# A change to a kernel

A Trainium2 kernel in raw Bass. Each change is traced through the code before it is run; then its result is given, and at the end why.

## The inputs

From the reference program:

~~~python
D_MODEL = 2048
BATCH = 1
SEQ = 256
DEPTH = 2
CHUNK = 64
N_A_LAYERS = DEPTH // 2
N_B_LAYERS = DEPTH - N_A_LAYERS
D_FF = 4 * D_MODEL
SSM_EXPAND = 2
D_INNER = SSM_EXPAND * D_MODEL
SSM_HEAD_DIM = 64
SSM_HEADS = D_INNER // SSM_HEAD_DIM
SSM_GROUPS = 8
SSM_STATE = 128
SSM_CONV = 4
CONV_DIM = D_INNER + 2 * SSM_GROUPS * SSM_STATE
IN_PROJ_DIM = 2 * D_INNER + 2 * SSM_GROUPS * SSM_STATE + SSM_HEADS
DIFF_HEAD_DIM = 128
DIFF_HEADS = D_MODEL // (2 * DIFF_HEAD_DIM)
DIFF_V_DIM = 2 * DIFF_HEAD_DIM
Q_BLOCK = 128
EPS = 1e-5
kernel_name = "yoco_mamba2_diff_attn_trunk"
_drawn_inputs = setup_inputs
def setup_inputs(seed: int = 0) -> dict:
    key = jax.random.key(seed)
    ks = jax.random.split(key, 26)
    f32 = jnp.float32
    def nrm(k, shape, scale):
        return jax.random.normal(k, shape, f32) * scale
    def gain(k, shape):
        return 1.0 + 0.02 * jax.random.normal(k, shape, f32)
    u = jax.random.uniform(ks[8], (N_A_LAYERS, SSM_HEADS), f32)
    dt0 = jnp.maximum(jnp.exp(u * (math.log(0.1) - math.log(0.001)) + math.log(0.001)), 1e-4)
    dt_bias = dt0 + jnp.log(-jnp.expm1(-dt0))
    a_log = jnp.log(jax.random.uniform(ks[9], (N_A_LAYERS, SSM_HEADS), f32, 1.0, 16.0))
    return {
        "x": jax.random.normal(ks[0], (BATCH, SEQ, D_MODEL), f32),
        "mlp_norm_w": gain(ks[1], (DEPTH, D_MODEL)),
        "w_up": nrm(ks[2], (DEPTH, D_MODEL, D_FF), D_MODEL ** -0.5),
        "w_down": nrm(ks[3], (DEPTH, D_FF, D_MODEL), D_FF ** -0.5),
        "ssm_norm_w": gain(ks[4], (N_A_LAYERS, D_MODEL)),
        "ssm_w_in": nrm(ks[5], (N_A_LAYERS, D_MODEL, IN_PROJ_DIM), D_MODEL ** -0.5),
        "ssm_conv_w": nrm(ks[6], (N_A_LAYERS, SSM_CONV, CONV_DIM), SSM_CONV ** -0.5),
        "ssm_conv_b": nrm(ks[7], (N_A_LAYERS, CONV_DIM), 0.02),
        "ssm_dt_bias": dt_bias,
        "ssm_a_log": a_log,
        "ssm_d": gain(ks[10], (N_A_LAYERS, SSM_HEADS)),
        "ssm_out_norm_w": gain(ks[11], (N_A_LAYERS, D_INNER)),
        "ssm_w_out": nrm(ks[12], (N_A_LAYERS, D_INNER, D_MODEL), D_INNER ** -0.5),
        "kv_norm_w": gain(ks[13], (D_MODEL,)),
        "w_kv": nrm(ks[14], (D_MODEL, 2 * D_MODEL), D_MODEL ** -0.5),
        "k_norm_w": gain(ks[15], (DIFF_HEAD_DIM,)),
        "attn_norm_w": gain(ks[16], (N_B_LAYERS, D_MODEL)),
        "w_q": nrm(ks[17], (N_B_LAYERS, D_MODEL, D_MODEL), D_MODEL ** -0.5),
        "q_norm_w": gain(ks[18], (N_B_LAYERS, DIFF_HEAD_DIM)),
        "lam_q1": nrm(ks[19], (N_B_LAYERS, DIFF_HEAD_DIM), 0.1),
        "lam_k1": nrm(ks[20], (N_B_LAYERS, DIFF_HEAD_DIM), 0.1),
        "lam_q2": nrm(ks[21], (N_B_LAYERS, DIFF_HEAD_DIM), 0.1),
        "lam_k2": nrm(ks[22], (N_B_LAYERS, DIFF_HEAD_DIM), 0.1),
        "subln_w": gain(ks[23], (N_B_LAYERS, DIFF_V_DIM)),
        "w_o": nrm(ks[24], (N_B_LAYERS, D_MODEL, D_MODEL), D_MODEL ** -0.5),
    }
def setup_inputs(seed=0):
    import zlib
    import numpy as np
    out = dict(_drawn_inputs(seed))
    spreads = {}
    factors = {'mlp_norm_w': 2.732,
     'ssm_d': 4.763,
     'ssm_out_norm_w': 3.509,
     'kv_norm_w': 6.789,
     'k_norm_w': 8.0,
     'attn_norm_w': 8.0,
     'q_norm_w': 8.0,
     'lam_k1': 2.73,
     'subln_w': 7.95}
    for name, (base, spread) in spreads.items():
        noise = np.random.default_rng([zlib.crc32(name.encode()), seed]).standard_normal(out[name].shape)
        drawn = base * np.exp(spread * noise) if base else spread * noise
        out[name] = __import__('jax').numpy.asarray(drawn.astype(out[name].dtype))
    for name, factor in factors.items():
        out[name] = (out[name] * factor).astype(out[name].dtype)
    return out
~~~

## The kernel

This version passes the check below. Parts that the changes do not touch are left out, as marked.

~~~python
import math
import numpy as np
import concourse.bass as bass
import concourse.mybir as mybir
from contextlib import ExitStack
F32 = mybir.dt.float32
F32R = mybir.dt.float32r
ALU = mybir.AluOpType
ACT = mybir.ActivationFunctionType
AX = mybir.AxisListType
P = 128
SEQ, D, FF = 256, 2048, 8192
TT = SEQ // P
KT = D // P
NB = 512
INNER, HEADS, HP, GROUPS = 4096, 64, 64, 8
HG = HEADS // GROUPS
GC = INNER // GROUPS
CH = 64
TAPS = 4
CT = (INNER + 2 * GROUPS * P) // P
# ... lines 22 to 66 left out
    first = FRESH_UNITS if c == 0 else UP_UNITS
# ... lines 68 to 88 left out
C_CONV, C_CBIAS, C_NORM = 0, TAPS * CT, (TAPS + 1) * CT
# ... lines 90 to 107 left out
class Chain:
    def __init__(self, eng, sem):
        self.eng, self.sem, self.n, self.base = eng, sem, 0, 0
# ... lines 111 to 114 left out
    def count(self, ins):
        ins.then_inc(self.sem, 1)
        self.n += 1
        return self.n
    def after(self, n):
        self.eng.wait_ge(self.sem, self.base + n)
    def enter(self, i, first, per):
        self.before = self.n
# ... lines 123 to 140 left out
def trunk(nc, x, mlp_norm_w, w_up, w_down, ssm_norm_w, ssm_w_in, ssm_conv_w, ssm_conv_b, ssm_dt_bias,
# ... lines 142 to 144 left out
    with ctx:
        def sb(name, shape, dt=F32):
            return ctx.enter_context(nc.sbuf_tensor(name, shape, dt))
        sems = {}
        def sem(name):
            if name not in sems:
                sems[name] = ctx.enter_context(nc.semaphore(name))
            return sems[name]
# ... lines 153 to 164 left out
        colv = sb("colv", [P, 6, HEADS])
# ... lines 166 to 185 left out
        xraw = view(1024).rearrange("p (t c) -> p t c", t=TT)
        bcx = view(512).rearrange("p (i t) -> p i t", i=2)
        bct = view(512).rearrange("p (i t) -> p i t", i=2)
        cvx = view(1024).rearrange("p (i t) -> p i t", i=4)
        th = view(512).rearrange("p (i t) -> p i t", i=2)
# ... lines 191 to 196 stand in the diff
        cb = view(384)
        lamv = view(4 * P, 0).rearrange("p (n c) -> p n c", n=4)
# ... lines 199 to 230 left out
        channels = (qT.rearrange("p s t -> p (s t)"), s1.rearrange("p s k -> p (s k)"))
        acc = [ctx.enter_context(nc.psum_tensor(f"acc{i}", [P, TT, NB], F32)) for i in range(2)]
# ... lines 233 to 238 stand in the diff
        halves = (acc[0], acc[1])
        form_bank = {"P1": aux[0][:, 0, :], "P5": aux[0][:, 1, :], "P6": aux[1][:, 0, :], "P7": aux[1][:, 1, :],
                     "P2": acc[0][:, 0, :], "P4": acc[0][:, 1, :], "P3": acc[1][:, 0, :]}
# ... lines 242 to 244 left out
        wo_banks = (acc[0], acc[1], aux[1], aux[0])
        out_banks = (acc[0], acc[1], aux[0], aux[1])
        rows_dram = nc.dram_tensor("decay_rows", [HEADS, SEQ], F32).ap()
        conv_w = lambda j, ct: col(par, ct + (C_CONV + j * CT))
        conv_b = lambda ct: col(par, ct + C_CBIAS)
        param = lambda c: col(par, c)
        def to_channels(bank):
            return lambda i, t: bank[:, i // 2, (i % 2) * SEQ + t * P:(i % 2) * SEQ + (t + 1) * P]
        def turned_tile(bank, i):
            return bank[:, i // 2, (i % 2) * SEQ:(i % 2 + 1) * SEQ]
# ... lines 255 to 257 left out
        def squares(ap):
            return ap.rearrange("p (b i) -> p b i", i=32)
        x_banks = (acc[1], aux[0], aux[1], acc[0])
        block = ctx.enter_context(nc.Block())
        @block.sync
        def _(sp):
            x_v = x[0].rearrange("(t p) c -> p t c", p=P)
            def load(pos, off, parts):
                wait(sp, sem("lo_made"), pos.done(off) - RING)
                dst = raw[:, pos.raw_slot(off), :].rearrange("p (c k n) -> p c k n", c=len(parts), k=parts[0].shape[1])
                for c, src in enumerate(parts):
                    sp.dma_start(dst[:, c], src).then_inc(sem(f"raw_in{pos.raw_slot(off)}"), 32 // len(parts))
# ... lines 270 to 287 left out
            def group(g, first=False):
                pos = Pos(IN0, g, PER_GROUP)
                for j in range(4):
                    if first and j == 3:
                        param_rows()
                    load(pos, j, [w_in[:, 4 * j:4 * j + 4, one(g * P + (2 * INNER + i * GROUPS * P), P)] for i in range(2)])
                blocks(pos, 4, w_in, g * GC + INNER, 8)
                blocks(pos, 12, w_in, g * GC, 8)
# ... lines 296 to 301 left out
            def mlp(layer, base, load0):
# ... lines 303 to 309 left out
                def direct_load(n, src):
                    sp.wait_ge(sem("lo_made"), direct[n] + 1)
                    slot = (load0 + n) % RING
                    sp.dma_start(raw[:, slot, :].rearrange("p (k n) -> p k n", k=2), src).then_inc(sem(f"raw_in{slot}"), 32)
# ... lines 314 to 359 left out
        def _(pe):
# ... lines 361 to 371 left out
            def piece(pos, off, ps, ncol, kt, first, last):
                pe.wait_ge(sem("lo_made"), pos.done(off))
# ... lines 374 to 401 left out
            def transposes(dst, src, tiles=4):
                for i in range(tiles):
                    for t in range(TT):
                        tr = pe.transpose(dst(i, t), src(i, t), ident[:, :])
                return tr
            pe.wait_ge(sem("ident_made"), 2)
            pe.wait_ge(sem("norm_in"), 16)
            pe.transpose(acc[0][:, 0, 0:KT], prow[0:KT, 3, :], ident[0:KT, 0:KT]).then_inc(sem("norm_turned"), 1)
            def turn_x(i):
# ... lines 411 to 413 left out
                transposes(to_channels(x_banks[i]), lambda c, t: h[:, t, (4 * i + c) * P:(4 * i + c + 1) * P]).then_inc(sem("x_turned"), 1)
            def dt_product(i):
                pe.wait_ge(sem("lo_made"), 1)
                pe.wait_ge(sem("x_split"), i + 1)
                o = acc[1][0:HEADS, 0, 0:SEQ]
# ... lines 419 to 427 left out
            for i in range(20):
                pe.transpose(acc[1][:, 1, 0:P], ident[:, :], ident[:, :])
# ... lines 430 to 432 left out
            def turn_dt_and_params():
                pe.wait_ge(sem("dtT_made"), 1)
                for t in range(TT):
                    tr = pe.transpose(acc[1][:, 1, t * HEADS:(t + 1) * HEADS], dtT[0:HEADS, t * P:(t + 1) * P], ident[0:HEADS, 0:HEADS])
# ... lines 437 to 439 left out
                c = 0
                for r, n in enumerate(ROWS):
# ... lines 442 to 452 stand in the diff
                        xk = xtok[:, 2 * (k % 2):2 * (k % 2) + 2, t, k // 2, :]
                        for q in range(2):
                            mm = pe.matmul(aux[1][q * CH:(q + 1) * CH, t, c].rearrange("p (j c) -> p j c", j=2),
                                           m0[:, k, t * P + q * CH:t * P + (q + 1) * CH], xk, start=True, stop=True)
                mm.then_inc(sem("y_ready"), 1)
            def decays():
# ... lines 459 to 461 left out
                    pe.matmul(aux[1][0:HEADS, 0, t * P:(t + 1) * P], da[:, t, :], kmat[:, 4, :], start=True, stop=True)
                o = lambda n: aux[1][:, 1, n * HEADS:(n + 1) * HEADS]
# ... lines 464 to 482 stand in the diff
                        piece(pos, j, acc[0], NB, RA + 2 * (j - 4), j == 4, j == 11)
                    else:
                        piece(pos, j, acc[1], NB, RA + 2 * (j - 12), j == 12, j == 19)
                    if j == 1 and first:
                        turn_dt_and_params()
                    if j == 3 and first:
                        rs_over_partitions()
                    if j == 6 and first:
# ... lines 491 to 512 stand in the diff
                    pe.wait_ge(sem("gate_lo"), GROUPS - 2)
                    pe.wait_ge(sem("x_read"), GROUPS)
# ... lines 515 to 526 stand in the diff
                for k in range(2):
                    for t in range(TT):
# ... lines 529 to 597 left out
            def turn_q(r):
                pe.wait_ge(sem("q_normed"), r + 1)
                transposes(to_channels(aux[1]), lambda i, t: kq[:, t, i * P:(i + 1) * P]).then_inc(sem("q_turned"), 1)
# ... lines 601 to 630 left out
            def turn_o(r):
                pe.wait_ge(sem("o_normed"), r + 1)
                transposes(to_channels(aux[0]), lambda i, t: ob[:, t, i * P:(i + 1) * P]).then_inc(sem("o_turned"), 1)
# ... lines 634 to 696 left out
        def _(act_e):
# ... lines 698 to 703 left out
            def hi(pos, off):
                a.wait_ge(sem(f"raw_in{pos.raw_slot(off)}"), pos.turn(off) * 32)
                wait(a, sem("w_used"), pos.done(off) - RING)
                a.activation(whi[:, pos.slot(off), :], raw[:, pos.raw_slot(off), :], ACT.Copy).then_inc(sem("hi_made"), 1)
# ... lines 708 to 713 left out
            a.activation(par[:, N_SSM:N_SSM + KT], acc[0][:, 0, 0:KT], ACT.Copy).then_inc(sem("norm_made"), 1)
# ... lines 715 to 724 left out
            def start(j):
                if j == 0:
                    x_squares(0)
                if j == 1:
                    x_squares(1)
                    a.wait_ge(sem("w_used"), 1)
                    a.activation(dtT[0:HEADS, :], acc[1][0:HEADS, 0, 0:SEQ], ACT.Copy).then_inc(sem("dtT_made"), 1)
# ... lines 732 to 734 left out
                if j == 3:
                    a.wait_ge(sem("dt_abs"), 1)
                    a.activation(dts[:, 2, :], dts[:, 1, :], ACT.Exp, scale=-1.0).then_inc(sem("dt_exp"), 1)
                if j == 4:
                    a.wait_ge(sem("par_turned"), 1)
                    a.activation(par[:, 0:C_NORM], aux[1][:, 0, 0:C_NORM], ACT.Copy, scale=0.5)
                    a.activation(par[:, N_MLP0:N_SUB], aux[1][:, 0, N_MLP0:N_SUB], ACT.Copy).then_inc(sem("par_made"), 1)
                    a.activation(par[:, N_SUB:], aux[1][:, 0, N_SUB:PARAMS], ACT.Copy, scale=1.0 - LAMBDA_INIT).then_inc(sem("par_made"), 1)
# ... lines 743 to 748 left out
                if j == 8:
                    a.wait_ge(sem("decays_ready"), 1)
                    a.activation(rowsb[0:HEADS, :], aux[1][0:HEADS, 0, 0:SEQ], ACT.Copy).then_inc(sem("rows_made"), 1)
                    a.activation(colv[:, 0:4, :].rearrange("p n h -> p (n h)"), aux[1][:, 1, 0:4 * HEADS], ACT.Copy)
                    a.activation(colv[:, 4:6, :].rearrange("p n h -> p (n h)"), aux[1][:, 1, 4 * HEADS:6 * HEADS], ACT.Exp).then_inc(sem("decays_read"), 1)
            def gate_hi(r):
                a.wait_ge(sem("g_channels"), r * 64 + 64)
                for i in range(4):
# ... lines 757 to 778 stand in the diff
                    ins.then_inc(sem("g_normed"), 1)
            def read_x_product(dst, ps, n):
                for t in range(TT):
                    ins = a.activation(dst[:, t, :], ps[:, t, 0:n], ACT.Copy, scale=x_rs[:, t:t + 1])
                return ins
            def group(g, first, second=False):
                pos = Pos(IN0, g, PER_GROUP)
                for j in range(PER_GROUP):
# ... lines 787 to 793 stand in the diff
                        for i in range(2):
                            ct = g + (INNER // P + i * GROUPS)
                            ins = a.activation(bct[:, i, :], bcx[:, i, :], ACT.Identity,
                                               bias=conv_b(ct), scale=conv_w(3, ct))
                        ins.then_inc(sem("bc_tap"), 1)
                    if j == 10:
# ... lines 800 to 802 left out
                        a.activation(th, bct, ACT.Tanh).then_inc(sem("bc_tanh"), 1)
                    if not first:
                        tail(j, g - 1)
                    if j == 14:
                        a.wait_ge(sem("cb_ready"), g + 1)
                        if not first:
                            a.wait_ge(sem("y_ready"), g)
                        a.activation(cb, aux[0][:, 1, 0:3 * P], ACT.Copy).then_inc(sem("cb_read"), 1)
                    if j == 15:
                        if first:
                            a.wait_ge(sem("x_rstd"), 1)
# ... lines 814 to 831 stand in the diff
            group(1, False, True)
            with a.Fori(2, GROUPS) as g:
                group(g, False)
# ... lines 835 to 842 left out
            def resid_hi(n, turned, targets, signal="turned_hi"):
                a.wait_ge(sem("spread"), turned * 64)
                for region, w in targets:
                    for i in range(4):
                        ins = a.activation(squares(st[:, region + 4 * n + i, 0, :]), channel_tiles[turned % 2][:, i], ACT.Copy, scale=param(w + 4 * n + i))
                ins.then_inc(sem(signal), 1)
# ... lines 849 to 855 stand in the diff
                if i == 24:
                    gate_hi(GROUPS - 1)
# ... lines 858 to 862 left out
            def mlp(layer, base, load0, R, T, T_carry, before, after):
# ... lines 864 to 871 left out
                def form_hi(unit, form, made):
                    i = form_buffer[form]
                    if form in ("P1", "P2", "P3"):
                        a.wait_ge(sem(f"quad_in{i}"), 32 * (made + 1))
                    else:
                        a.wait_ge(sem("t_made"), 4 * made + {"P5": 1, "P7": 2, "P6": 3, "P4": 4}[form])
                    a.wait_ge(sem("w_used"), unit + 1 - RING)
                    a.activation(whi[:, unit % RING, :], quad[:, i, :], ACT.Copy).then_inc(sem("hi_made"), 1)
                def first_form(unit, made, free, n):
# ... lines 881 to 892 left out
                def sums_hi(n, made, src):
                    a.wait_ge(sem("sums_made"), 5 * layer + made)
                    a.activation(st[:, SX + n:SX + n + 4, 0, :], src.rearrange("p t c -> p (t c)").rearrange("p (f x) -> p f x", f=4),
                                 ACT.Copy).then_inc(sem("sums_hi"), 1)
                for c in range(4):
                    for p, (at, units) in enumerate(chunk_pairs(c)):
                        start = base + chunk_start(c) + at
                        made = 15 * layer + formed(c, p)
# ... lines 901 to 947 left out
            def read_q(r):
                a.wait_ge(sem("w_used"), Pos(ATT0, r, PER_PAIR).done(23))
                a.wait_ge(sem("k_turned"), r + 1)
                read_scaled(lambda t: kq[:, t, :], acc[1]).then_inc(sem("q_read"), 1)
            def make_qT(r):
                a.wait_ge(sem("q_turned"), r + 1)
                a.activation(qT, whole(aux[1]), ACT.Copy, scale=param(N_Q)).then_inc(sem("qT_made"), 1)
# ... lines 955 to 985 left out
            def pair(j, first):
                pos = Pos(ATT0, j, PER_PAIR)
                for i in range(PER_PAIR):
# ... lines 989 to 1022 left out
                    if i == (20 if first else 19):
# ... lines 1024 to 1026 left out
                        read_scaled(lambda t: kq[:, t, :], acc[0]).then_inc(sem("k_read"), 1)
# ... lines 1028 to 1054 left out
        def _(v):
            link = Chain(v, sem("v_chain"))
            def lo(pos, off):
                v.wait_ge(sem("hi_made"), pos.done(off))
                s = pos.slot(off)
                v.tensor_tensor(wlo[:, s, :], raw[:, pos.raw_slot(off), :], whi[:, s, :].bitcast(F32), ALU.subtract).then_inc(sem("lo_made"), 1)
# ... lines 1061 to 1072 left out
            def lambda_sums():
                v.wait_ge(sem("lam_in"), 4 * 16)
                for i in range(2):
                    last = v.tensor_tensor(lamt[:, i, :], lamv[:, 2 * i, :], lamv[:, 2 * i + 1, :], ALU.mult)
                link(last)
                v.tensor_reduce(lam_s, lamt, AX.X, ALU.add).then_inc(sem("lam_summed"), 1)
# ... lines 1079 to 1084 left out
            def start(j):
# ... lines 1086 to 1089 left out
                if j == 2:
# ... lines 1091 to 1101 left out
                    ins.then_inc(sem("dt_read"), 1)
                    v.wait_ge(sem("dt_read"), 1)
# ... lines 1104 to 1116 left out
                if j == 6:
                    for n in (7, 5, 3):
                        link(v.scalar_tensor_tensor(tm(7), tm(7), 1.0 / n, tm(6), ALU.add, ALU.mult))
                if j == 7:
                    link(v.scalar_tensor_tensor(tm(7), tm(7), 1.0, tm(5), ALU.add, ALU.mult))
                    link(v.tensor_scalar(tm(1), tm(0), 0.0, None, ALU.max))
                    link(v.scalar_tensor_tensor(dt[:, :, :].rearrange("p t h -> p (t h)"), tm(7), 2.0, tm(1), ALU.mult, ALU.add))
# ... lines 1124 to 1128 left out
                if j == 10:
                    v.wait_ge(sem("decays_read"), 1)
                    link(v.tensor_tensor(colv[:, 4, :], colv[:, 4, :], dt[:, 0, :], ALU.mult))
# ... lines 1132 to 1135 left out
            def conv(pairs):
                made, last = [0, 0], [None, None]
                for sh in range(1, TAPS):
                    for i, (dst, src, ct) in enumerate(pairs):
                        if sh > 1:
                            link.after(made[i])
                        last[i] = v.scalar_tensor_tensor(dst[:, sh:], src[:, 0:SEQ - sh], conv_w(TAPS - 1 - sh, ct), dst[:, sh:], ALU.mult, ALU.add)
                        if sh < TAPS - 1:
                            made[i] = link.count(last[i])
# ... lines 1145 to 1152 stand in the diff
                every = cols(table, r * HG, HG).rearrange("p (k a) -> p a k", a=2)[:, half]
                return every.unsqueeze(2).unsqueeze(3).to_broadcast([P, 4, 2, 32])
# ... lines 1155 to 1158 left out
            heads = lambda ap: ap.rearrange("p (h c) -> p h c", h=HG)
            def gate_lo(r):
                v.wait_ge(sem("gate_hi"), r + 1)
                for i in range(4):
                    kt = r * 4 + (RB + i)
                    ins = v.scalar_tensor_tensor(squares(one_tile(st, kt, 1)), g_tiles[:, i], param(r * 4 + (N_OUT + i)),
# ... lines 1165 to 1189 stand in the diff
                        for half in range(2):
                            v.tensor_tensor(in_order(gbuf[:, t, :], half), heads_tok(t, half), half_heads(dskip[:, :], r, half), ALU.mult)
                    for half in range(2):
                        ins = v.tensor_tensor(in_order(xe, half), heads_tok(0, half), half_heads(colv[:, 4, :], r, half), ALU.mult)
                    ins.then_inc(sem("x_skip"), 1)
                    v.wait_ge(sem("x_skip"), r + 1)
                    for t in range(TT):
# ... lines 1197 to 1218 stand in the diff
            def group(g, first, second=False):
# ... lines 1220 to 1227 stand in the diff
                        v.wait_ge(sem("w_used"), pos.done(3))
                        if first:
                            v.wait_ge(sem("rs_row_made"), 1)
                        v.tensor_tensor(bcx, aux[0][:, :, 0:SEQ], rs_row[:, :].unsqueeze(1).to_broadcast([P, 2, SEQ]), ALU.mult).then_inc(sem("bc_read"), 1)
                    if j == 9:
# ... lines 1233 to 1239 stand in the diff
                        v.tensor_tensor(rows, rows, from_token, ALU.add).then_inc(sem("exponents"), 1)
# ... lines 1241 to 1252 stand in the diff
                group(g, False)
                link.leave(GROUPS - 2)
            def add_resid(n, pos, last, scaled, ps):
                v.wait_ge(sem("w_used"), pos.done(last))
                hb = h[:, :, n * NB:(n + 1) * NB]
                if not scaled:
                    v.tensor_tensor(hb, ps[:, :, :], hb, ALU.add).then_inc(sem("resid_added"), 1)
                    return
                for t in range(TT):
                    ins = v.scalar_tensor_tensor(hb[:, t], ps[:, t, :], h_rs[:, t:t + 1], hb[:, t], ALU.mult, ALU.add)
                ins.then_inc(sem("resid_added"), 1)
            def turn(src, n, parity):
                wait(v, sem("spread_out"), (n - 2) * 16)
                v.transpose(squares_t[parity].rearrange("p (t q k i) -> p t k q i", q=4, k=4, t=TT),
                            src.rearrange("p t (k q i) -> p t k q i", k=4, q=4)).then_inc(sem("turned"), 1)
# ... lines 1268 to 1270 left out
            def resid_lo(n, turned, targets, ready=None, signal="turned_lo"):
                v.wait_ge(sem(ready[0] if ready else "turned_hi"), ready[1] if ready else turned)
                for region, w in targets:
                    for i in range(4):
                        kt = region + 4 * n + i
                        ins = v.scalar_tensor_tensor(squares(st[:, kt, 1, :]), channel_tiles[turned % 2][:, i], param(w + 4 * n + i),
                                                     squares(st[:, kt, 0, :].bitcast(F32)), ALU.mult, ALU.subtract)
                ins.then_inc(sem(signal), 1)
            def resid_ms(squared):
                v.wait_ge(sem("h_squared"), squared)
                link(v.tensor_reduce(h_ms, h_ss.rearrange("p (t n) -> p t n", t=TT), AX.X, ALU.add))
                return mean_eps(h_ms, h_ms, D, EPS)
# ... lines 1283 to 1289 stand in the diff
                if i == 24:
                    gate_lo(GROUPS - 1)
# ... lines 1292 to 1297 left out
            def add_half(layer, n, unit):
                half = n % 2
                v.wait_ge(sem("w_used"), unit + 1)
                v.tensor_tensor(sums[half], halves[half][:, :, :], sums[half], ALU.add).then_inc(sem("half_read"), 1)
            def add_down(layer, c, n, R, unit):
# ... lines 1303 to 1305 left out
                for t in range(TT):
                    ins = v.scalar_tensor_tensor(hb[:, t], sums[n % 2][:, t, :], h_rs[:, t:t + 1], hb[:, t], ALU.mult, ALU.add)
                ins.then_inc(sem("resid_added"), 1)
            def mlp(layer, base, load0, R, T, T_carry, before, after, prev, squared):
# ... lines 1310 to 1321 left out
                def t1_t3(made):
                    v.wait_ge(sem("quad_in1"), 32 * (made + 1))
                    v.tensor_tensor(quad[:, 0, :], quad[:, 1, :], quad[:, 0, :], ALU.subtract).then_inc(sem("t_made"), 1)
                    v.wait_ge(sem("quad_in3"), 32 * (made + 1))
                    v.tensor_tensor(quad[:, 1, :], quad[:, 3, :], quad[:, 1, :], ALU.subtract).then_inc(sem("t_made"), 1)
                def t2(made):
                    v.wait_ge(sem("t_made"), 4 * made + 1)
                    v.tensor_tensor(quad[:, 0, :], quad[:, 3, :], quad[:, 0, :], ALU.subtract).then_inc(sem("t_made"), 1)
                def t4(made):
                    v.wait_ge(sem("t_made"), 4 * made + 3)
                    v.tensor_tensor(quad[:, 2, :], quad[:, 2, :], quad[:, 0, :], ALU.subtract).then_inc(sem("t_made"), 1)
                def add_forms(unit, made):
                    v.wait_ge(sem("form_copied"), made + 1)
# ... lines 1335 to 1339 left out
                    v.tensor_tensor(c22, form_bank["P5"], u3, ALU.add).then_inc(sem("forms_read"), 1)
                    v.wait_ge(sem("forms_read"), made + 1)
                def token_sums(dst, a11, a12, a21, a22):
                    f = dst.rearrange("p t c -> p (t c)").rearrange("p (f x) -> p f x", f=4)
                    s1, s2, s3, s4 = (f[:, i].rearrange("p (k b i) -> p k b i", k=2, i=32) for i in range(4))
                    made = link.count(v.tensor_tensor(s1, a21, a22, ALU.add))
# ... lines 1346 to 1359 left out
                def sums_lo(n, made, src):
                    v.wait_ge(sem("sums_hi"), 5 * layer + made)
# ... lines 1362 to 1378 left out
                for c in range(4):
                    for p, (at, units) in enumerate(chunk_pairs(c)):
                        start = base + chunk_start(c) + at
                        made = 15 * layer + formed(c, p)
# ... lines 1383 to 1468 left out
            def normalise(count, signal):
                v.wait_ge(sem("kq_rstd"), count)
# ... lines 1471 to 1583 left out
            for t in range(TT):
                v.wait_ge(sem("last_ready"), t + 1)
                last = h[:, t, 3 * NB:]
                v.scalar_tensor_tensor(last, halves[1][:, t, :], h_rs[:, t:t + 1], last, ALU.mult, ALU.add).then_inc(sem("last_added"), 1)
        @block.gpsimd
        def _(gp):
# ... lines 1590 to 1632 left out
            def rows_of(g):
                src = rows_dram[one(g * HG, HG), :]
                gp.dma_start(m0, src.unsqueeze(0).to_broadcast([P, HG, SEQ])).then_inc(sem("row_in"), 16)
# ... lines 1636 to 1638 left out
            def mask_cb(g):
                gp.wait_ge(sem("cb_read"), g + 1)
                keep(cb.rearrange("p (n l) -> p n l", l=P)[:, 0:3:2, :], [[0, TT], [1, P]], 0, -1, 0.0, "cb_masked")
# ... lines 1642 to 1644 left out
            def x_back(r):
                gp.wait_ge(sem("x_out"), r * 16 + 16)
# ... lines 1647 to 1652 stand in the diff
            def g_back(r):
                gp.wait_ge(sem("g_out"), r * 16 + 16)
                for q in range(4):
                    gp.dma_start(zg[32 * q:32 * q + 32].rearrange("c t f -> c (t f)").rearrange("c (b f) -> c b f", f=P),
                                 gate_dram[:, :, :, q, :].rearrange("t b c f -> c (t b) f")).then_inc(sem("g_channels"), 16)
# ... lines 1658 to 1670 stand in the diff
            x_back(GROUPS - 1)
            gate_rstd(GROUPS - 1)
            g_out(GROUPS - 1)
            g_back(GROUPS - 1)
# ... lines 1675 to 1695 left out
            def kq_rstd(count):
                gp.wait_ge(sem("kq_ms"), count)
# ... lines 1698 to 1736 left out
~~~

## The check

Each version is built for the chip and then run in the instruction-level simulator with its race detector on. The run must end, and the outputs must be finite and agree with the reference within bounds. A version can fail by a data race, a semaphore race, a deadlock, NaN or inf, wrong values, a read of memory that it has not written, or a refusal by the build. The simulator fills memory that was never written with NaN and refuses most reads of bytes that still belong to an earlier tile.

## Change 1, to the kernel above

~~~diff
--- before.py
+++ after.py
@@ -191,6 +191,7 @@
         gbuf = view(1024).rearrange("p (t c) -> p t c", t=TT)
         xdt = view(1024).rearrange("p (t c) -> p t c", t=TT)
         xtok = xdt.rearrange("p t c -> p (t c)").rearrange("p (q t k c) -> p q t k c", q=4, t=TT, k=4)
+        x_raw_tiles = xraw.rearrange("p t c -> p (t c)").rearrange("p (b k i) -> p k b i", k=4, i=32)
         g_tiles = zg.rearrange("p t c -> p (t c)").rearrange("p (b k i) -> p k b i", k=4, i=32)
         m0 = view(2048).rearrange("p (h l) -> p h l", h=HG)
         xe, off = view(512), view(512)
@@ -233,6 +234,7 @@
         aux = [ctx.enter_context(nc.psum_tensor(f"aux{i}", [P, TT, NB], F32)) for i in range(2)]
         spread_dram = nc.dram_tensor("spread", [2, TT, 4, 32, 4, P], F32).ap()
         gate_dram = nc.dram_tensor("gate", [TT, 4, 32, 4, P], F32).ap()
+        x_raw_dram = nc.dram_tensor("x_raw", [TT, 4, 32, 4, P], F32).ap()
         back_dram = nc.dram_tensor("back", [4, 32, 4, 2 * P], F32).ap()
         keys_dram = nc.dram_tensor("keys", [TT, 4, 32, 4, P], F32).ap()
         banks = acc + aux
@@ -442,11 +444,16 @@
                     tr = pe.transpose(aux[1][:, 0, c:c + n], prow[0:n, r, :], ident[0:n, 0:n])
                     c += n
                 tr.then_inc(sem("par_turned"), 1)
-            def scan(r):
+            def scan(r, bc):
                 pe.wait_ge(sem("xdt_made"), r + 1)
                 pe.wait_ge(sem("m_made"), r + 1)
                 pe.wait_ge(sem("z_read"), r + 1)
-                pe.matmul(acc[1][:, 0, :], cb[:, P:2 * P], xe, start=True, stop=True)
+                pe.wait_ge(sem("bc_read"), bc)
+                if isinstance(r, int) and r == 0:
+                    pe.wait_ge(sem("decays_read"), 1)
+                else:
+                    pe.wait_ge(sem("y_read"), r)
+                pe.matmul(aux[0][:, 0, :], cb[:, P:2 * P], xe, start=True, stop=True)
                 for k in range(HG):
                     c = slice(k * HP, (k + 1) * HP)
                     for t in range(TT):
@@ -464,19 +471,17 @@
                 for n, k, t in ((0, 0, 0), (1, 1, 0), (2, 0, 1), (3, 1, 1), (4, 2, 0), (5, 3, 1)):
                     mm = pe.matmul(o(n), kmat[:, k, :], da[:, t, :], start=True, stop=True)
                 mm.then_inc(sem("decays_ready"), 1)
-            def group(g, first):
+            def group(g, first, second=False):
                 pos = Pos(IN0, g, PER_GROUP)
                 for j in range(PER_GROUP):
-                    if j == 0:
-                        if not first:
-                            pe.wait_ge(sem("cb_read"), g)
+                    if j == 0 and not first:
+                        pe.wait_ge(sem("cb_read"), g)
+                        if not second:
+                            pe.wait_ge(sem("off_scaled"), g - 1)
                     if j == 4 and not first:
                         pe.wait_ge(sem("x_read"), g)
-                    if j == 12:
-                        if first:
-                            pe.wait_ge(sem("dt_read"), 1)
-                        else:
-                            pe.wait_ge(sem("off_scaled"), g)
+                    if j == 12 and first:
+                        pe.wait_ge(sem("dt_read"), 1)
                     if j < 4:
                         bc_piece(pos, j)
                     elif j < 12:
@@ -491,22 +496,16 @@
                         pe.wait_ge(sem("par_made"), 2)
                         pe.wait_ge(sem("rs_row_made"), 1)
                         decays()
-                    if j == 8 and not first:
-                        scan(g - 1)
+                    if j == 10 and not first:
+                        scan(g - 1, g + 1)
                     if j == 10:
                         pe.wait_ge(sem("bc_conv"), g + 1)
                         b, c = bct[:, 0, :], bct[:, 1, :]
                         pe.matmul(aux[0][:, 1, 0:SEQ], b[:, 0:P], c, start=True, stop=True)
                         pe.matmul(aux[0][:, 1, SEQ:SEQ + P], b[:, P:], c[:, P:], start=True, stop=True).then_inc(sem("cb_ready"), 1)
-                    if j == 14:
-                        pe.wait_ge(sem("x_read"), g + 1)
-                        if first:
-                            pe.wait_ge(sem("decays_read"), 1)
-                        else:
-                            pe.wait_ge(sem("y_read"), g)
-                        transposes(to_channels(aux[1]), lambda i, t: xraw[:, t, i * P:(i + 1) * P]).then_inc(sem("x_raw_turned"), 1)
             group(0, True)
-            with pe.Fori(1, GROUPS) as g:
+            group(1, False, True)
+            with pe.Fori(2, GROUPS) as g:
                 group(g, False)
             for i, (n, kt) in enumerate(OUT_ORDER):
                 if i == 0:
@@ -515,12 +514,13 @@
                 if n == 0 and kt in (24, 28):
                     pe.wait_ge(sem("gate_lo"), GROUPS - 1 if kt == 24 else GROUPS)
                 if n == 1 and kt == 0:
-                    pe.wait_ge(sem("y_read"), GROUPS)
+                    pe.wait_ge(sem("z_read"), GROUPS)
                 if n == 2 and kt == 0:
                     pe.wait_ge(sem("cb_read"), GROUPS)
+                    pe.wait_ge(sem("y_read"), GROUPS)
                 piece(Pos(OUT0), i, out_banks[n], NB, RB + kt, kt == 0, kt == 30)
-                if i == 9:
-                    scan(GROUPS - 1)
+                if i == 11:
+                    scan(GROUPS - 1, GROUPS)
             def direct_piece(unit, ps, kt, starts, last):
                 pe.wait_ge(sem("lo_made"), unit + 1)
                 hi, lo = (v[:, unit % RING, :].rearrange("p (k n) -> p k n", k=2) for v in (whi, wlo))
@@ -757,22 +757,32 @@
                     ins = a.activation(squares(one_tile(st, r * 4 + (RB + i), 0)), g_tiles[:, i], ACT.Copy, scale=param(r * 4 + (N_OUT + i)))
                 ins.then_inc(sem("gate_hi"), 1)
             def tail(j, r):
-                if j == 1:
+                if j == 0:
+                    a.wait_ge(sem("x_raw_turned"), r * 64 + 64)
+                    for i in range(4):
+                        ct = r * 4 + i
+                        a.activation(squares(cvx[:, i, :]), x_raw_tiles[:, i], ACT.Identity,
+                                     bias=conv_b(ct), scale=conv_w(3, ct)).then_inc(sem("x_tap"), 1)
+                if j == 2:
+                    a.wait_ge(sem("x_conv_lin"), r * 4 + 2)
+                    a.wait_ge(sem("bc_conv"), r + 1)
+                    a.activation(th, cvx[:, 0:2, :], ACT.Tanh).then_inc(sem("x_tanh"), 1)
+                if j == 3:
                     a.wait_ge(sem("x_conv_lin"), r * 4 + 4)
                     a.wait_ge(sem("x_conv"), r * 2 + 1)
                     a.activation(th, cvx[:, 2:4, :], ACT.Tanh).then_inc(sem("x_tanh"), 1)
-                if j == 5:
+                if j == 6:
                     a.wait_ge(sem("w_used"), Pos(IN0, r, PER_GROUP).done(19))
                     wait(a, sem("gate_lo"), r)
                     for t in range(TT):
                         ins = a.activation(zg[:, t, :], acc[1][:, t, :], ACT.Tanh, scale=x_rh[:, t:t + 1])
                     ins.then_inc(sem("z_tanh"), 1)
-                if j == 15:
+                if j == 16:
                     a.wait_ge(sem("gated"), r + 1)
                     for t in range(TT):
                         ins = a.activation(zg[:, t, :], gbuf[:, t, :], ACT.Square, accum_out=g_ss[:, t:t + 1])
                     ins.then_inc(sem("g_squared"), 1)
-                if j == 17:
+                if j == 18:
                     a.wait_ge(sem("g_rstd"), r + 1)
                     for t in range(TT):
                         ins = a.activation(gbuf[:, t, :], gbuf[:, t, :], ACT.Copy, scale=g_rs[:, t:t + 1])
@@ -787,7 +797,7 @@
                     hi(pos, j)
                     if first:
                         start(j)
-                    if j == 4 and not first and not second:
+                    if j == 5 and not first and not second:
                         gate_hi(g - 2)
                     if j == 8:
                         a.wait_ge(sem("bc_read"), g + 1)
@@ -814,18 +824,9 @@
                         a.wait_ge(sem("w_used"), pos.done(11))
                         read_x_product(xraw, acc[0], NB).then_inc(sem("x_read"), 1)
                     if j == 18:
-                        a.wait_ge(sem("x_raw_turned"), g + 1)
-                        for i in range(4):
-                            ct = g * 4 + i
-                            a.activation(cvx[:, i, :], turned_tile(aux[1], i), ACT.Identity,
-                                         bias=conv_b(ct), scale=conv_w(3, ct)).then_inc(sem("x_tap"), 1)
-                    if j == 17:
                         a.wait_ge(sem("exponents"), g + 1)
                         a.activation(m0, m0, ACT.Relu, scale=-1.0).then_inc(sem("clamped"), 1)
                     if j == 19:
-                        a.wait_ge(sem("x_conv_lin"), g * 4 + 2)
-                        a.wait_ge(sem("bc_conv"), g + 1)
-                        a.activation(th, cvx[:, 0:2, :], ACT.Tanh).then_inc(sem("x_tanh"), 1)
                         a.wait_ge(sem("clamped"), g + 1)
                         a.activation(m0, m0, ACT.Exp, scale=-1.0).then_inc(sem("decay_made"), 1)
             group(0, True)
@@ -849,7 +850,7 @@
             to_mlp0, to_att, to_mlp1 = [(RA, N_MLP0)], [(RA, N_KV), (RC, N_ATT)], [(RA, N_MLP1)]
             for i in range(len(OUT_ORDER)):
                 hi(Pos(OUT0), i)
-                if i == 4:
+                if i == 5:
                     gate_hi(GROUPS - 2)
                 if i != 8:
                     tail(i if i < 8 else i - 1, GROUPS - 1)
@@ -1145,8 +1146,19 @@
                 return last
             def conv_x(r, i0):
                 v.wait_ge(sem("x_tap"), r * 4 + (i0 + 2))
-                for ins in conv([(cvx[:, i, :], turned_tile(aux[1], i), r * 4 + i) for i in (i0, i0 + 1)]):
-                    ins.then_inc(sem("x_conv_lin"), 1)
+                made = {}
+                for sh in range(1, TAPS):
+                    for edge in (0, 1):
+                        for i in (i0, i0 + 1):
+                            dst, src, w = squares(cvx[:, i, :]), x_raw_tiles[:, i], conv_w(TAPS - 1 - sh, r * 4 + i)
+                            dst, src = (dst[:, 1:, 0:sh], src[:, :7, 32 - sh:]) if edge else (dst[:, :, sh:], src[:, :, 0:32 - sh])
+                            if sh > 1:
+                                link.after(made[edge, i])
+                            ins = v.scalar_tensor_tensor(dst, src, w, dst, ALU.mult, ALU.add)
+                            if sh < TAPS - 1:
+                                made[edge, i] = link.count(ins)
+                            elif edge:
+                                ins.then_inc(sem("x_conv_lin"), 1)
             def by_head(table, r):
                 return cols(table, r * HG, HG).unsqueeze(2).to_broadcast([P, HG, HP])
             def half_heads(table, r, half):
@@ -1165,25 +1177,27 @@
                                                  squares(one_tile(st, kt, 0).bitcast(F32)), ALU.mult, ALU.subtract)
                 ins.then_inc(sem("gate_lo"), 1)
             def tail(j, r):
-                if j == 0:
+                if j in (0, 1):
+                    conv_x(r, 2 * j)
+                if j == 2:
                     v.wait_ge(sem("x_tanh"), r * 2 + 1)
                     v.scalar_tensor_tensor(cvx[:, 0:2, :], th, 1.0, cvx[:, 0:2, :], ALU.add, ALU.mult).then_inc(sem("x_conv"), 1)
-                if j == 1:
+                if j == 3:
                     v.wait_ge(sem("decay_made"), r + 1)
                     v.wait_ge(sem("cb_masked"), r + 1)
                     both = m0.rearrange("p h (t l) -> p h t l", t=TT)
                     within = cb.rearrange("p (n l) -> p n l", l=P)[:, 0:3:2, :]
                     v.tensor_tensor(both, both, within.unsqueeze(1).to_broadcast([P, HG, TT, P]), ALU.mult).then_inc(sem("m_made"), 1)
-                if j == 2:
+                if j == 4:
                     v.wait_ge(sem("x_tanh"), r * 2 + 2)
                     v.scalar_tensor_tensor(cvx[:, 2:4, :], th, 1.0, cvx[:, 2:4, :], ALU.add, ALU.mult).then_inc(sem("x_conv"), 1)
                     v.wait_ge(sem("x_conv"), r * 2 + 2)
                     v.transpose(gbuf.rearrange("p t c -> p (t c)").rearrange("p (b t k i) -> p k t b i", b=4, t=TT, k=4),
                                 cvx.rearrange("p k (t b i) -> p k t b i", t=TT, b=4)).then_inc(sem("x_squares"), 1)
-                if j == 6:
+                if j == 7:
                     v.wait_ge(sem("z_tanh"), r + 1)
                     v.scalar_tensor_tensor(zg, zg, 1.0, acc[1][:, :, :], ALU.add, ALU.mult).then_inc(sem("z_read"), 1)
-                if j == 8:
+                if j == 10:
                     v.wait_ge(sem("x_tokens"), r * 64 + 64)
                     v.wait_ge(sem("dskip_in"), 16)
                     for t in range(TT):
@@ -1197,22 +1211,22 @@
                         for half in range(2):
                             ins = v.tensor_tensor(heads_tok(t, half), heads_tok(t, half), half_heads(dt[:, t, :], r, half), ALU.mult)
                     ins.then_inc(sem("xdt_made"), 1)
-                if j == 13:
+                if j == 14:
                     v.wait_ge(sem("y_ready"), r + 1)
-                    v.tensor_tensor(heads(off), heads(acc[1][:, 0, :]), by_head(colv[:, 5, :], r), ALU.mult).then_inc(sem("off_scaled"), 1)
+                    v.tensor_tensor(heads(off), heads(aux[0][:, 0, :]), by_head(colv[:, 5, :], r), ALU.mult).then_inc(sem("off_scaled"), 1)
                     v.tensor_tensor(gbuf, aux[1][:, :, :], gbuf, ALU.add).then_inc(sem("y_summed"), 1)
                     v.wait_ge(sem("off_scaled"), r + 1)
                     v.wait_ge(sem("y_summed"), r + 1)
                     v.tensor_tensor(gbuf[:, 1, :], gbuf[:, 1, :], off, ALU.add).then_inc(sem("y_read"), 1)
-                if j == 14:
+                if j == 15:
                     v.wait_ge(sem("y_read"), r + 1)
                     for t in range(TT):
                         ins = v.scalar_tensor_tensor(gbuf[:, t, :], gbuf[:, t, :], x_rs[:, t:t + 1], zg[:, t, :], ALU.mult, ALU.mult)
                     ins.then_inc(sem("gated"), 1)
-                if j == 16:
+                if j == 17:
                     v.wait_ge(sem("g_squared"), r + 1)
                     mean_eps(g_ms, g_ss, GC, 4 * EPS).then_inc(sem("g_ms"), 1)
-                if j == 17:
+                if j == 18:
                     v.wait_ge(sem("g_normed"), r + 1)
                     v.transpose(xdt.rearrange("p t c -> p (t c)").rearrange("p (t q k i) -> p t k q i", t=TT, q=4, k=4),
                                 gbuf.rearrange("p t (k q i) -> p t k q i", k=4, q=4)).then_inc(sem("g_turned"), 1)
@@ -1220,8 +1234,12 @@
                 pos = Pos(IN0, g, PER_GROUP)
                 for j in range(PER_GROUP):
                     lo(pos, j)
-                    if j == 4 and not first and not second:
+                    if j == 5 and not first and not second:
                         gate_lo(g - 2)
+                    if j == 15:
+                        v.wait_ge(sem("x_read"), g + 1)
+                        v.transpose(cvx.rearrange("p i l -> p (i l)").rearrange("p (t q k i) -> p t k q i", t=TT, q=4, k=4),
+                                    xraw.rearrange("p t (k q i) -> p t k q i", k=4, q=4)).then_inc(sem("raw_squares"), 1)
                     if not first:
                         tail(j, g - 1)
                     if j == 7:
@@ -1233,7 +1251,7 @@
                         v.wait_ge(sem("bc_tap"), g + 1)
                         conv([(bct[:, i, :], bcx[:, i, :], g + (INNER // P + i * GROUPS))
                               for i in range(2)])[1].then_inc(sem("bc_conv_lin"), 1)
-                    if j == 16:
+                    if j == 17:
                         v.wait_ge(sem("row_in"), g * 16 + 16)
                         from_token = cols3(colv, 0, 4, g * HG).rearrange("p c h -> p h c").unsqueeze(3).to_broadcast([P, HG, 4, CH])
                         rows = m0.rearrange("p h (c l) -> p h c l", c=4)
@@ -1241,12 +1259,10 @@
                     if j == 10:
                         v.wait_ge(sem("bc_tanh"), g + 1)
                         v.scalar_tensor_tensor(bct, th, 1.0, bct, ALU.add, ALU.mult).then_inc(sem("bc_conv"), 1)
-                    if j in (18, 19):
-                        conv_x(g, 2 * (j - 18))
                     if first:
                         start(j)
             group(0, True)
-            GROUP_LINKS = 12
+            GROUP_LINKS = 20
             group(1, False, True)
             with v.Fori(2, GROUPS) as g:
                 link.enter(g, 2, GROUP_LINKS)
@@ -1283,7 +1299,7 @@
             to_mlp0, to_att, to_mlp1 = [(RA, N_MLP0)], [(RA, N_KV), (RC, N_ATT)], [(RA, N_MLP1)]
             for i in range(len(OUT_ORDER)):
                 lo(Pos(OUT0), i)
-                if i == 4:
+                if i == 5:
                     gate_lo(GROUPS - 2)
                 if i != 8:
                     tail(i if i < 8 else i - 1, GROUPS - 1)
@@ -1647,6 +1663,14 @@
                 for b in range(4):
                     gp.dma_start(xtok[32 * b:32 * b + 32].rearrange("i q t k c -> i q (t k c)"),
                                  back_dram[:, :, b, :].rearrange("q i f -> i q f")).then_inc(sem("x_tokens"), 16)
+            def x_raw_spread(g):
+                gp.wait_ge(sem("raw_squares"), g + 1)
+                gp.dma_start(x_raw_dram.rearrange("t b c q f -> (b c) t (q f)"),
+                             cvx.rearrange("p i l -> p (i l)").rearrange("p (t f) -> p t f", t=TT)).then_inc(sem("x_raw_out"), 16)
+                gp.wait_ge(sem("x_raw_out"), g * 16 + 16)
+                for q in range(4):
+                    gp.dma_start(xraw[32 * q:32 * q + 32].rearrange("c t f -> c (t f)").rearrange("c (b f) -> c b f", f=P),
+                                 x_raw_dram[:, :, :, q, :].rearrange("t b c f -> c (t b) f")).then_inc(sem("x_raw_turned"), 16)
             def g_out(r):
                 gp.wait_ge(sem("g_turned"), r + 1)
                 gp.dma_start(gate_dram.rearrange("t b c q f -> (b c) t (q f)"), xdt).then_inc(sem("g_out"), 16)
@@ -1658,13 +1682,15 @@
             gp.wait_ge(sem("decays_read"), 1)
             rows_of(0)
             mask_cb(0)
+            x_raw_spread(0)
             for g in range(1, GROUPS):
                 x_out(g - 1)
                 x_back(g - 1)
                 gp.wait_ge(sem("y_ready"), g)
                 rows_of(g)
+                mask_cb(g)
+                x_raw_spread(g)
                 gate_rstd(g - 1)
-                mask_cb(g)
                 g_out(g - 1)
                 g_back(g - 1)
             x_out(GROUPS - 1)
~~~

### Trace

1. Hunks, in order.
- Views: `x_raw_tiles` is a second view of `xraw` (8 blocks × 4 tiles × 32). DRAM `x_raw` is new.
- PE `scan(r, bc)`: the `xe` product moves from `acc[1][:, 0, :]` to `aux[0][:, 0, :]`, with new waits on `bc_read` and `decays_read`/`y_read`.
- PE `group`: the j==0 wait gains `off_scaled`, the j==12 wait shrinks, scan moves from 8 to 10, the PE transposes of `xraw` go, and group 1 is peeled.
- PE OUT: waits move and scan goes from i==9 to 11.
- ACT `tail`: x taps now read `x_raw_tiles`; the stages move; the j==18/19 parts are cut; `gate_hi` goes from 4 to 5.
- DVE: `conv_x` on 32-token squares with edges; `tail` stages move; `raw_squares` is added at j==15; exponents move to 17; `GROUP_LINKS` is 20; `gate_lo` goes to 5.
- gpsimd: `x_raw_spread`, and `mask_cb` earlier.

2. Layout of the round trip. The DVE transpose takes token (t, b, c), channel (k, q, i) to partition 32b+i, free (t, q, k, c) of `cvx`. The store writes `x_raw[t, b, i, q, (k c)]`. The read-back for each q puts it at partition 32q+i, block (t b), offset (k c). `x_raw_tiles` reads `(b k i)`, so tile k, partition 32q+i, token 128t+32b+c. That is the channel-major tile, with 8 blocks of 32 tokens, matching `squares(cvx[:, i, :])`, [P, 8, 32]. Values are right.

3. Does the blocked convolution cover each tap once? For shift sh, edge 0 does columns sh..31 from 0..31-sh of the same block. Edge 1 does columns 0..sh-1 of blocks 1..7 from the last sh columns of blocks 0..6. Block 0's head gets nothing, as in the former `dst[:, sh:]`. The weight index `TAPS - 1 - sh` is unchanged.

4. Same-engine hazards there. The Trainium skill's VectorE page warns that a read-after-write on that engine needs a semaphore. Counts for sh=1 are (0,i0)=1, (0,i1)=2, (1,i0)=3, (1,i1)=4. At sh=2, edge 0 (columns 2..31) overlaps only sh=1 edge 0, and waits for it. Edge 1 (columns 0..1) overlaps sh=1 edge 1 at column 0 and edge 0 at column 1; it waits for 3, which follows 1. At sh=3, edge 1 (columns 0..2) touches sh=2 edge 0 at column 2 and waits for the later edge-1 count. Within one shift the two edges are disjoint. The final edge-0 instructions carry no increment, but the edge-1 ones that do come later on VectorE, which the PSUM page calls strict FIFO. Closed.

5. Link count. `conv_x` now counts 2 shifts × 2 edges × 2 tiles = 8, twice per group is 16, and `conv` for B/C counts 4. The total is 20, against 8+4=12 before. `GROUP_LINKS = 20` agrees.

6. `x_conv_lin` rises by 2 per `conv_x`: after r=0, j=0 it is 2, after j=1 it is 4; ACT waits `r * 4 + 2` and `r * 4 + 4`. `x_tap` rises by 4 per group, and `conv_x` needs r*4+2 and r*4+4. For r=7: 30 and 32. These meet.

7. `cvx` and `xraw` ownership. ACT writes `xraw` at j==15; DVE waits `x_read` g+1 and transposes to `cvx`; gpsimd waits `raw_squares` g+1, stores, waits `x_raw_out` g*16+16, then overwrites `xraw`. The transpose has read `xraw` and the store has landed. ACT then waits `r * 64 + 64`, which is all four loads of 16, and overwrites `cvx`. Could the next group's ACT write of `xraw` catch `conv_x` still reading? ACT at j==3 waits for `x_conv_lin` r*4+4, before j==15. Could `raw_squares` of g overwrite `cvx` under a tanh? DVE has waited for `x_tanh` r*2+2 at tail 4. The next DRAM store follows `raw_squares`, which is behind `conv_x`, `x_tap` and the loads. All closed.

8. PSUM: `aux[0]` bank 0. In group g B/C products write it at j=0..3, DVE reads at j==7 (`bc_read`), scan(g-1) writes at j==10 after `bc_read` g+1, and DVE reads at tail 14 (`off_scaled`). Group 2 waits `off_scaled` 1 at j==0, group 7 waits 6; group 1 has no earlier off product. Bank 1 holds the C·B product; ACT reads bank 1 while DVE reads bank 0, so no collision.

9. `acc[1]`: the z product at j==12 of group g overwrites z of g-1. The removed `off_scaled` wait is replaced by scan's `z_read` wait at j==10 on the same PE queue. Group 0 keeps `dt_read`. `aux[1]`: scan(0) waits `decays_read`, scan(r) waits `y_read` r; the transposes that once used it are gone. `isinstance` selects r==0 in the peeled group 1.

10. OUT stage. scan(7) is at i==11, and DVE tail(10) is at i=11 because i==8 is skipped. `n == 1` into `acc[1]` waits `z_read` 8; `n == 2` into `aux[0]` waits `cb_read` 8 and `y_read` 8. `n == 3` into `aux[1]` relies on following n==2; `OUT_ORDER` is left out, so that cannot be read.

11. Deadlock, group g, r=g-1. ACT tail 0 needs gpsimd's spread(r), issued after `raw_squares` in group r. DVE 0 and 1 need ACT 0; ACT 2 needs DVE 0; DVE 2 needs ACT 2; ACT 3 needs DVE 1 and 2; DVE 4 needs ACT 3. `x_out` follows. ACT 6 needs `gate_lo` r, made at DVE j==5: for g=2 that is count 1, r=1. DVE 7 needs ACT 6. DVE 10 needs `x_tokens`; PE 10 needs DVE 10, whose `bc_conv` comes later in the same j and does not need the scan. DVE 14 needs PE 10.

12. The late half: ACT 14 needs `cb_ready`, `y_ready`. gpsimd waits `y_ready`, `cb_read`, then `raw_squares` (DVE 15, needing ACT 15). ACT 16 needs `gated` (DVE 15); `g_ms` is DVE 17, `gate_rstd` follows the spread, ACT 18 needs `g_rstd`, and DVE 18 needs ACT 18. ACT's exponent wait at 18 comes from DVE 17, whose rows were requested before. No cycle.

13. Other moved buffers. `th`: ACT 2 waits `bc_conv` r+1, and B/C tanh at j==10 follows `bc_linear` work at DVE 9, later than x_conv at DVE 4; step 13's name should read `bc_conv_lin`, whose ACT-side wait is in left-out lines. `m0`: `rows_of(g)` follows `y_ready` g; exponents at DVE 17 precede ACT 18 and 19. `cb`: ACT overwrites after `y_ready` g, and `mask_cb` still follows `cb_read`. `zg` at ACT 6 follows `gate_lo` r.

14. Operand legality. The new taps read and write SBUF from partition 0, so both DVE inputs start in one quadrant. `off` has a single PSUM input. DMA touches only SBUF and DRAM. The transpose has the shape of the existing `g_turned` one. Whether other views alias `cvx` or `xraw` early or late is left out.

15. No fault found. The riskiest new access is the reuse of `cvx` as staging for the raw x transpose and of `xraw` as its return; `gp.wait_ge(sem("x_raw_out"), g * 16 + 16)` and ACT's `x_raw_turned` wait at `r * 64 + 64` close it. What remains is unseen: `OUT_ORDER` and aliasing views. The forecast is a pass.

Verdict before the run: it passes the check (chance of passing: 84 in 100).

### Result

The version passed the check. It also gave the right result on a Trainium2 chip.

## Why change 1 passed

A near version failed with a data race:

~~~text
PsumBankConflict: PSUM bank conflict (core 0): DVE READ(acc1) and the earlier PE WRITE(acc1) both use PSUM bank 2, partitions 0-31, and nothing orders them: the earlier instruction is PE instruction #636 and engine DVE is only synchronized with PE instructions through #620.
Prior Instruction I-2454 :  PE Matmult out=[dt.float32@acc1_set:[[1024, 128], [1, 512]]] in=[dt.float32r@w_lo_set+1024:[[4096, 128], [1, 512]], dt.float32r@stationary_set:[[24576, 128], [1, 128]]] start_tensor_calc=False stop_tensor_calc=False tile_size=(128, 128) tile_position=(0, 0) 
[cut]
~~~

From that version to this one:

~~~diff
--- before.py
+++ after.py
@@ -1214,5 +1214,5 @@
                 if j == 14:
                     v.wait_ge(sem("y_ready"), r + 1)
-                    v.tensor_tensor(heads(off), heads(acc[1][:, 0, :]), by_head(colv[:, 5, :], r), ALU.mult).then_inc(sem("off_scaled"), 1)
+                    v.tensor_tensor(heads(off), heads(aux[0][:, 0, :]), by_head(colv[:, 5, :], r), ALU.mult).then_inc(sem("off_scaled"), 1)
                     v.tensor_tensor(gbuf, aux[1][:, :, :], gbuf, ALU.add).then_inc(sem("y_summed"), 1)
                     v.wait_ge(sem("off_scaled"), r + 1)
~~~

The easiest place to break is the bank of the `off` product. The change drops the j == 12 wait on `off_scaled`, g, so z pieces may write `acc[1]` before DVE's stage 14. Only `z_read`, waited for in `scan`, still precedes them.

That is safe because both ends moved. PE writes `pe.matmul(aux[0][:, 0, :], cb[:, P:2 * P], xe, ...)`, and DVE reads `heads(aux[0][:, 0, :])` after `y_ready`, r + 1. `bc_read`, g + 1, keeps the product off B data still being read. `off_scaled`, g - 1, holds the next B/C products from group 2 on, and `y_read`, GROUPS, holds the n == 2 output product.

The near version differs in one line: DVE still read `heads(acc[1][:, 0, :])`. The message names a DVE read and an earlier PE write of acc1 in PSUM bank 2, with DVE synchronized through #620 and the write at #636. Its output is 512 wide, so it is likely a later z piece.

The deciding rule is in the message: an engine pair on one bank and partitions needs an order. The Trainium skill's PSUM page says the same for the chip, by bank and quadrant.

The trace in hindsight. Step 8 decided it: it followed `aux[0]` bank 0 from the B/C products through `bc_read`, scan and stage 14, with group 2 waiting for 1 and group 7 for 6. Step 9 covered `acc[1]` through `z_read`. Step 15 named the `cvx` and `xraw` round trip as the riskiest access, whereas the near version broke at the `off` read; steps 8 and 9 already hold the reasons that close it. The counts recompute: 16 + 4 = 20 links, and 30 and 32 for r = 7. Step 10 on `OUT_ORDER`, step 13 on the wait before the B/C tanh and step 14 on aliasing rested on left-out lines; the pass shows no checker failure there.

To carry over. When a product moves to another PSUM bank and the old bank's wait is removed, check that the matmul and every read of the product name the new bank, and that the new bank's next writer waits for the last of those reads.
